# A change to a kernel

A Trainium2 kernel in raw Bass. Each change is traced through the code before it is run; then its result is given, and at the end why.

## The inputs

From the reference program:

~~~python
D_MODEL = 1024
BATCH = 1
SEQ = 1024
DEPTH = 1
N_META = 16
D_MIX = D_MODEL
LRU_WIDTH = D_MIX // 2
LRU_HEADS = 8
LRU_HEAD_DIM = LRU_WIDTH // LRU_HEADS
LRU_CONV = 4
LRU_C = 8.0
MLA_HEADS = 8
QK_NOPE = 64
QK_ROPE = 32
QK_DIM = QK_NOPE + QK_ROPE
V_DIM = (D_MIX - LRU_WIDTH) // MLA_HEADS
Q_LORA = 256
KV_LORA = 128
ROPE_THETA = 10000.0
Q_BLOCK = 128
D_FF = 2816
FFN_CONV = 3
EPS = 1e-6
NEG_INF = -1e30
IN_COLS = 2 * LRU_WIDTH + Q_LORA + KV_LORA + QK_ROPE
kernel_name = "hymba_rglru_mla_convglu_encoder"
_drawn_inputs = setup_inputs
def setup_inputs(seed: int = 0) -> dict:
    key = jax.random.key(seed)
    ks = jax.random.split(key, 32)
    f32 = jnp.float32
    def nrm(k, shape, fan_in):
        return jax.random.normal(k, shape, f32) * (fan_in ** -0.5)
    def gain(k, shape):
        return 1.0 + 0.02 * jax.random.normal(k, shape, f32)
    L = DEPTH
    a0 = jax.random.uniform(ks[10], (L, 2, LRU_WIDTH), f32, 0.9, 0.999)
    return {
        "x": jax.random.normal(ks[0], (BATCH, SEQ, D_MODEL), f32),
        "meta_tokens": jax.random.normal(ks[1], (N_META, D_MODEL), f32),
        "norm_mix_g": gain(ks[2], (L, D_MODEL)),
        "w_in": nrm(ks[3], (L, D_MODEL, IN_COLS), D_MODEL),
        "conv_lru_w": nrm(ks[4], (L, LRU_CONV, LRU_WIDTH), LRU_CONV),
        "conv_lru_b": 0.01 * jax.random.normal(ks[5], (L, LRU_WIDTH), f32),
        "lru_w_a": nrm(ks[6], (L, 2, LRU_HEADS, LRU_HEAD_DIM, LRU_HEAD_DIM), LRU_HEAD_DIM),
        "lru_b_a": 0.1 * jax.random.normal(ks[7], (L, 2, LRU_WIDTH), f32),
        "lru_w_x": nrm(ks[8], (L, 2, LRU_HEADS, LRU_HEAD_DIM, LRU_HEAD_DIM), LRU_HEAD_DIM),
        "lru_b_x": 0.1 * jax.random.normal(ks[9], (L, 2, LRU_WIDTH), f32),
        "lru_lambda": jnp.log(a0) - jnp.log1p(-a0),
        "lru_gate_g": gain(ks[11], (L, LRU_WIDTH)),
        "q_latent_g": gain(ks[12], (L, Q_LORA)),
        "w_uq": nrm(ks[13], (L, Q_LORA, MLA_HEADS * QK_DIM), Q_LORA),
        "kv_latent_g": gain(ks[14], (L, KV_LORA)),
        "w_ukv": nrm(ks[15], (L, KV_LORA, MLA_HEADS * (QK_NOPE + V_DIM)), KV_LORA),
        "q_norm_g": gain(ks[16], (L, QK_DIM)),
        "k_norm_g": gain(ks[17], (L, QK_DIM)),
        "mla_out_g": gain(ks[18], (L, MLA_HEADS * V_DIM)),
        "w_out": nrm(ks[19], (L, D_MIX, D_MODEL), D_MIX),
        "norm_ffn_g": gain(ks[20], (L, D_MODEL)),
        "w_ffn_up": nrm(ks[21], (L, D_MODEL, 2 * D_FF), D_MODEL),
        "conv_ffn_w": nrm(ks[22], (L, FFN_CONV, D_FF), FFN_CONV),
        "conv_ffn_b": 0.01 * jax.random.normal(ks[23], (L, D_FF), f32),
        "w_ffn_down": nrm(ks[24], (L, D_FF, D_MODEL), D_FF),
    }
def setup_inputs(seed=0):
    import zlib
    import numpy as np
    out = dict(_drawn_inputs(seed))
    spreads = {}
    factors = {'lru_b_a': 4.846,
     'lru_b_x': 3.138,
     'lru_gate_g': 5.191,
     'q_latent_g': 5.53,
     'kv_latent_g': 3.043,
     'q_norm_g': 5.045,
     'k_norm_g': 5.48,
     'mla_out_g': 5.512,
     'norm_ffn_g': 5.176,
     'conv_ffn_b': 8.0}
    for name, (base, spread) in spreads.items():
        noise = np.random.default_rng([zlib.crc32(name.encode()), seed]).standard_normal(out[name].shape)
        drawn = base * np.exp(spread * noise) if base else spread * noise
        out[name] = __import__('jax').numpy.asarray(drawn.astype(out[name].dtype))
    for name, factor in factors.items():
        out[name] = (out[name] * factor).astype(out[name].dtype)
    return out
~~~

## The kernel

This version passes the check below. Parts that the changes do not touch are left out, as marked.

~~~python
from contextlib import ExitStack
import numpy as np
import concourse.bass as bass
from concourse import mybir
F32 = mybir.dt.float32
F32R = mybir.dt.float32r
ACT = mybir.ActivationFunctionType
ALU = mybir.AluOpType
AX = mybir.AxisListType
P = 128
D = 1024
KD = D // P
META = 16
SEQ = 1024
T = META + SEQ
XT = SEQ // P
NT = XT + 1
LRU = 512
LF = LRU // P
# ... lines 20 to 22 left out
NOPE, ROPE = 64, 32
# ... lines 24 to 27 left out
NFF = FF // P
# ... lines 29 to 62 left out
def split_products(nc, out, w_h, w_l, x_h, x_l, first, last):
    nc.tensor.matmul(out, w_h, x_h, start=first, stop=False)
    nc.tensor.matmul(out, w_h, x_l, start=False, stop=False)
    return nc.tensor.matmul(out, w_l, x_h, start=False, stop=last)
M_SMALL = 0
M_YL = 1400
M_A = M_YL + LF * T
# ... lines 70 to 93 left out
M_LRU = M_XC1 + T
# ... lines 95 to 102 left out
def front_phase(nc, place, con, yl, qk, v, bank, dram, sem):
# ... lines 104 to 113 left out
    A, X, W = ([place(f"lru_{name}{d}", M_LRU + T * (3 * d + i), (T,)) for d in range(2)]
# ... lines 115 to 144 left out
    half = ROPE // 2
# ... lines 146 to 150 left out
        return LOAD_CH if (kind, f) in (("x", 0), ("c", 0)) else CH
# ... lines 152 to 175 left out
    def wait_read(eng, u):
        if u in act_reads:
            eng.wait_ge(sem["read_act"], act_reads.index(u) + 1)
        else:
            eng.wait_ge(sem["read_dve"], dve_reads.index(u) + 1)
    def last_user(b, n):
        return next((units[m] for m in range(n - 1, -1, -1) if bank_no[m] == b), None)
    LOADS = [(META, 0)] + [(P, META + P * i) for i in range(XT)]
# ... lines 184 to 205 left out
    with nc.Block() as block:
        @block.sync
        def _(sp):
            def load_x(j):
                if j == 0:
                    sp.dma_start(x_meta[0:META], dram["meta_tm"]).then_inc(sem["x_meta_in"], 16)
# ... lines 212 to 214 left out
                sp.dma_start(x_sb[(j - 1) % 4], dram["x_tm"][P * j - P:P * j, :]).then_inc(sem["xt_in"][(j - 1) % 4], 16)
            def load_w(n):
                if n >= 3:
                    wait_tile(sp, tiles[n - 3])
                if tiles[n][0] == "k":
                    sp.dma_start(w_raw[n % 3][:, :, 0:ROPE], dram["w_k"]).then_inc(sem["w_in"][n % 3], 16)
                else:
                    m = n if n < 7 else n - 1
                    sp.dma_start(w_raw[n % 3], dram["w_in"][m]).then_inc(sem["w_in"][n % 3], 16)
            def load_gw(f):
                if f:
                    wait_tile(sp, ("G", f - 1))
                sp.dma_start(gw_raw, dram["gate_w"][f]).then_inc(sem["gw_in"], 16)
            sp.dma_start(par, dram["par"]).then_inc(sem["par_in"], 16)
            sp.dma_start(ident, dram["ident"]).then_inc(sem["ident_in"], 16)
            load_x(0)
            load_x(1)
            sp.dma_start(mix_g, dram["mix_g"].unsqueeze(0).broadcast_to([P, D])).then_inc(sem["mix_g_in"], 16)
# ... lines 233 to 241 left out
            for name in ("gqk", "rope_c", "rope_s"):
                sp.dma_start(con[name], dram[name]).then_inc(sem["con_in"], 16)
# ... lines 244 to 258 left out
            sp.dma_start(uq_raw, dram["w_uq"].rearrange("(k p) n -> p k n", p=P)).then_inc(sem["uq_in"], 16)
            sp.dma_start(ukv_raw, dram["w_ukv"]).then_inc(sem["ukv_in"], 16)
        @block.gpsimd
        def _(pool):
# ... lines 263 to 303 left out
        def _(act):
# ... lines 305 to 312 left out
            def square_x(j):
                n, _ = LOADS[j]
# ... lines 315 to 319 left out
            def std_x(j):
                n, _ = LOADS[j]
# ... lines 322 to 359 left out
            def decay(f, between):
# ... lines 361 to 364 left out
                for d in range(2):
                    nc.scalar.activation(W[d], A[d], ACT.Tanh, bias=p2[d], scale=p2[d]).then_inc(sem["w_tanh"], 1)
# ... lines 367 to 370 left out
                for d in range(2):
                    nc.scalar.activation(A[d], A[d], ACT.Exp, bias=n4[d], scale=n4[d]).then_inc(sem["a_exp"], 1)
# ... lines 373 to 478 left out
        def _(dve):
# ... lines 480 to 488 left out
            def var_x(j):
                n, _ = LOADS[j]
# ... lines 491 to 493 left out
            def scale_x(j):
                n, _ = LOADS[j]
# ... lines 496 to 528 left out
            def low_c(k, c):
                c0, cn = chunk(("c", k, c))
                g = col("q_g", k) if k < 2 else col("kv_g", 0)
                dve.wait_ge(sem["c_hi"], c_units.index(("c", k, c)) + 1)
# ... lines 533 to 556 left out
            def recurrence(f):
# ... lines 558 to 569 left out
                nc.vector.tensor_tensor(yl[:, f, :], yl[:, f, :], W[1], ALU.add).then_inc(sem["lru_sum"], 1)
            def gate_out(f):
                dve.wait_ge(sem["lru_sum"], f + 1)
                wait_read(dve, ("g", f, 2))
                nc.vector.tensor_tensor(yl[:, f, :], yl[:, f, :], gel, ALU.mult).then_inc(sem["y_lru"], 1)
# ... lines 575 to 664 left out
            def sum_q(i):
                st = stat[0:rows(i), i % 2]
                dve.wait_ge(sem["q_squares"], i + 1)
                nc.vector.tensor_reduce(st[:, 16:24], qsq[0:rows(i)], AX.X, ALU.add).then_inc(sem["q_summed"], 1)
            def sum_k(i):
                st = stat[0:rows(i), i % 2]
                dve.wait_ge(sem["k_squares"], i + 1)
                nc.vector.tensor_reduce(st[:, 24:32], ksq[0:rows(i)], AX.X, ALU.add).then_inc(sem["k_summed"], 1)
# ... lines 673 to 710 left out
        def _(pe):
# ... lines 712 to 718 left out
            def transpose_x(j):
                n, _ = LOADS[j]
# ... lines 721 to 740 left out
            def gate_products(f):
                pe.wait_ge(sem["gw_lo"], f + 1)
                pe.wait_ge(sem["xc_lo"], f + 1)
                for u in units_of("G", f):
                    _, _, d, w, c = u
# ... lines 746 to 808 left out
M_YM = M_2
M_ATT = M_YM + (KD // 2) * (SEQ + 2)
SLOTS = NT
STACK = 80
PAIRS = XT // 2
NB = 7
PC = NB * (KD // 2) * P
M_XH = M_YL
M_H = M_XH + PAIRS * PC
M_R1 = M_H + XT * D
M_XL = M_YM + (KD // 2) * (SEQ + 2) - 2 * PC
M_R2 = M_XL + PAIRS * PC
M_WO = M_R1
# ... lines 822 to 829 left out
def attention_out_phase(nc, place, con, qk, v, yl, ym, res_t, x_h, x_l, up_raw, s_h, s_l, halo, bank, dram, sem):
# ... lines 831 to 848 left out
    x_one = place("x_one", M_ATT + 2 * T, (T,))[QK:QK + 2]
    x_all = place("x_all", M_ATT + 4 * T + 2 * T, (T,))[QK:QK + NX]
    x_row = place("x_row", M_ATT + 2 * T, (T,), parts=NX)
    M_Z = at
    assert M_Z % 8 == 0
# ... lines 854 to 857 left out
    def s_ps(g):
        return bank(2 * (g % 2), 2)
    o_ps = bank(4, 2)
# ... lines 861 to 867 left out
    def side_jobs(h, s):
        places = [None] * 4
        for plan, head in [(PREPARE, h + 1), (META_QUERIES, h), (LRU_SUMS, h)]:
            if 0 <= head < HEADS and not (plan is META_QUERIES and h != END) and not (plan is LRU_SUMS and h != END - 2):
                for i, kind in enumerate(plan.get(s, NONE)):
                    if kind:
                        assert places[i] is None
# ... lines 875 to 878 left out
    number = {j: n for n, j in enumerate(jobs)}
# ... lines 880 to 882 left out
    def side_of(j):
        n = number[j]
        return bank([6, 7, 0, 1, 2, 3][n % 6] if n < first else 6 + (n - first) % 2, 1)
# ... lines 886 to 890 left out
    def hi_upto(j):
        return sum(HIGH.get(i[0], 0) for i in jobs[:number[j]])
# ... lines 893 to 895 left out
    gain = {w: con["par"][0:QK, COLS["qk_g"] + i:COLS["qk_g"] + i + 1] for i, w in enumerate("qk")}
# ... lines 897 to 902 left out
    def y_of(h):
        return ym[half_of(h), h // 2, 0:SEQ]
# ... lines 905 to 907 left out
    def recip_row(eng, h):
# ... lines 909 to 911 left out
        eng.dma_start(dram["recip"].rearrange("(a b) -> a b", b=XT), rs).then_inc(sem["recip_row"], 16)
        eng.wait_ge(sem["recip_row"], 16 * (h + 1))
        if h:
            eng.wait_ge(sem["y_mul"], h)
# ... lines 916 to 923 stand in the diff
    raw0 = [place(f"wo_raw0{b}", at + half * b, (half,)) for b in range(3)] + [place("wo_raw07", M_ATT, (half,))]
    at += 3 * half
    y_sq2 = place("y_sq2", M_ATT + 4 * T, (SEQ + 2,))
    yl_h = [place(f"yl_h{b}", at + half * b, (LF, P), F32R) for b in range(2)]; at += 2 * half
    yl_l = [place(f"yl_l{b}", (M_QK, M_WO + KD * half)[b], (LF, P), F32R) for b in range(2)]
# ... lines 929 to 935 stand in the diff
    y_l = [place(f"y_l{b}", at + 2048 * b + 1024, (KD, P), F32R) for b in range(2)]; at += 4096
    hn = [place(f"hn{b}", at + D * b, (D,)) for b in range(2)]; at += 2 * D
    tb = [place(f"tok_sum{b}", at + half * b, (half,)) for b in range(3)]; at += 3 * half
    fg = place("ffn_g", at, (D,)); at += D
# ... lines 940 to 946 stand in the diff
    r_y, ss2, r2 = [stat[:, NT * w:NT * w + NT] for w in range(2)], stat[:, 32:32 + NT], stat[:, 48:48 + NT]
    def out_rows(i):
        return P if i < XT else 2
    def sum_cols(w, i):
        if w:
            return ym_cols(i)
        return slice(2 + P * i, 2 + P * i + P) if i < XT else slice(0, 2)
    def yl_cols(i):
        return slice(META + P * i, META + P * i + P) if i < XT else slice(META - 2, META)
# ... lines 956 to 994 stand in the diff
        return hn[t % 2]
    def hn_source(n):
        p, name = divmod(n, NB)[0], BLOCKS[n % NB]
        a, b = hn
        return {"b11": a[:, 0:half], "b21": a[:, half:], "b22": b[:, half:], "t1": tb[0], "t3": b[:, 0:half],
# ... lines 1000 to 1003 left out
    def block_ps(n):
        return bank(4 + n % 4)
    NBLK = PAIRS * NB
    def blocks_in(t):
        if t < 2:
            return []
        if t > NT - 1:
            return list(range(NBLK - 5, NBLK))
        p, odd = divmod(t - 2, 2)
        if odd:
            return [NB * p + j for j in (2, 3, 4, 5)]
        return ([NB * p - 1] if p else []) + [NB * p, NB * p + 1]
    with nc.Block() as block:
        @block.sync
        def _(sp):
            for h in range(HEADS):
                if h == END:
                    sp.wait_ge(sem["ysum"], 4)
                    for k in range(4):
                        sp.dma_start(raw_of(k), dram["w_out"][P * k:P * k + P, 0:half]).then_inc(sem["wo_a"][k], 16)
# ... lines 1024 to 1028 left out
                if h == END:
                    sp.wait_ge(sem["side_done"], number[("tm", END)] + 1)
                    for i in range(4):
                        sp.dma_start(res_t[:, i, :], dram["x_tm"][P * i:P * i + P, :]).then_inc(sem["res_a"], 16)
                if h:
                    recip_row(sp, h - 1)
            for i in range(4, XT):
                sp.dma_start(res_t[:, i, :], dram["x_tm"][P * i:P * i + P, :]).then_inc(sem["res_b"], 16)
            sp.wait_ge(sem["s_done"], SLOTS * END)
            for k in range(LF, KD):
# ... lines 1039 to 1056 stand in the diff
            def settle(ins):
                sets[0] += 1
                ins.then_inc(sem["b_set"], 1)
# ... lines 1060 to 1068 left out
            for kind, j in ORDER:
                pieces = y_pieces(kind, j)
                for m, (y, high, low_part) in enumerate(pieces):
                    pool.wait_ge(sem["y_hi"], y_count(kind, j) - len(pieces) + m + 1)
                    nc.gpsimd.tensor_tensor(low_part, y, f32(high), ALU.subtract).then_inc(sem["y_lo"], 1)
        @block.scalar
        def _(act):
            def job(j):
# ... lines 1077 to 1106 left out
                      .then_inc(sem["side_read_act"], 1)
                    return
                else:
# ... lines 1110 to 1118 stand in the diff
                k = m % KD
# ... lines 1120 to 1126 stand in the diff
                nc.scalar.activation(sq, y, ACT.Square).then_inc(sem["ysq"], 1)
            def std_y(w):
                act.wait_ge(sem["y_var"], 2 * w + 1)
# ... lines 1130 to 1133 left out
            def out_jobs(h, s):
                if 1 <= h <= LF and s == 0:
                    if h >= 3:
                        act.wait_ge(sem["ysum"], h - 2)
                    square(y_sum if h == 1 else y_sq, yl[:, h - 1, META - 2:])
                if (h, s) == (END - 2, 3):
                    std_y(0)
                if (h, s) == (END - 2, 2):
                    act.wait_ge(sem["side_done"], number[("ys", END - 2)] + 1)
                    act.wait_ge(sem["y_mul"], 4)
                    square(y_sum[:, 0:SEQ], ym[:, 0, 0:SEQ])
                if (h, s) == (END - 2, 4):
                    act.wait_ge(sem["ysum"], 3)
                    square(y_sq[:, 0:SEQ], ym[:, 1, 0:SEQ])
                if h == END - 1 and s >= 5:
                    split_w(s - 5)
                if (h, s) == (END, 1):
                    split_y("L", 0)
                if (h, s) == (END, 2):
                    act.wait_ge(sem["wo_lo"], 4)
                if (h, s) == (END, 3):
                    act.wait_ge(sem["y_mul"], 6)
                    square(y_sq2[:, 0:SEQ], ym[:, 2, 0:SEQ])
                if h == END and s in (2, 4, 5, 7, 8):
                    split_y("L", {2: 1, 4: 2, 5: 3, 7: 4, 8: 5}[s])
# ... lines 1159 to 1192 left out
            for m in range(LF, KD):
                split_w(m)
            split_y("L", 6)
            split_y("L", 7)
# ... lines 1197 to 1219 stand in the diff
                    act.wait_ge(sem["tok_sum"], 4 * p + 4)
                nc.scalar.activation(hn_of(t)[0:n], res(i)[0:n], ACT.Square, accum_out=ss2[0:n, t:t + 1]).then_inc(sem["h_sq"], 1)
            def std_h(t):
                n = out_rows(second[t])
                act.wait_ge(sem["h_var"], t + 1)
                nc.scalar.activation(ss2[0:n, t:t + 1], ss2[0:n, t:t + 1], ACT.Sqrt).then_inc(sem["h_std"], 1)
# ... lines 1226 to 1238 stand in the diff
                square_h(t)
                for n in blocks[1:1 if t == NT - 2 else 3]:
                    high_h(n)
                std_h(t)
                for n in blocks[1 if t == NT - 2 else 3:]:
                    high_h(n)
                if t == 1:
                    act.wait_ge(sem["up_in"][0], 16)
                    nc.scalar.activation(s_h[0], up_raw[:, 0].rearrange("p (k n) -> p k n", k=4), ACT.Copy)\
                      .then_inc(sem["up_hi"], 1)
            act.wait_ge(sem["halo_t"], 1)
            nc.scalar.activation(halo, bank(0)[:, 0:2 * KD].rearrange("p (k n) -> p k n", n=2)[:, :, 1], ACT.Copy)\
              .then_inc(sem["halo_in"], 1)
        @block.vector
        def _(dve):
# ... lines 1254 to 1264 left out
            def split_w(m):
                k = m % KD
                g = par[:, COLS["out_g"] + k:COLS["out_g"] + k + 1]
                dve.wait_ge(sem["wo_hi"], m + 1)
                if m == KD:
                    dve.wait_ge(sem["wo_mm"], XT + 1)
                nc.vector.scalar_tensor_tensor(out=wo(m // KD, k)[1], in0=raw_of(m), scalar=g,
                                               in1=f32(wo(m // KD, k)[0]), op0=ALU.mult, op1=ALU.subtract)\
                  .then_inc(sem["wo_lo"], 1)
            def sum_y(n, squares, sq, k):
                dve.wait_ge(sem["ysq"], squares)
                if n > 1:
                    dve.wait_ge(sem["ysum"], n - 1)
                w = SEQ if n > 3 else SEQ + 2
                nc.vector.tensor_tensor(y_sum[:, 0:w], y_sum[:, 0:w], sq[:, 0:w], ALU.add).then_inc(sem["ysum"], 1)
            def add(u, ps, w, i, c):
                n = out_rows(i)
                cs = slice(half * c, half * c + half)
                nc.vector.scalar_tensor_tensor(out=res(i)[0:n, cs], in0=ps[0:n], scalar=r_y[w][0:n, i:i + 1],
                                               in1=res(i)[0:n, cs], op0=ALU.mult, op1=ALU.add).then_inc(sem["h_done"], 1)
            def add_lru(j):
                dve.wait_ge(sem["wo_mm"], j + 1)
# ... lines 1287 to 1291 left out
            def out_jobs(h, s):
# ... lines 1293 to 1298 left out
                if h == END and s == 0:
                    split_w(0)
                    split_w(1)
                if h == END and s == 1:
                    split_w(2)
                    split_w(3)
                if (h, s) == (END, 4):
                    sum_y(5, 7, y_sq2, 2)
                if (h, s) == (HEADS, 1):
                    split_w(4)
                    split_w(5)
                    add_lru(4)
            def job(j):
# ... lines 1312 to 1329 left out
                elif kind == "am":
                    s3 = side[:, 0:XT * META].rearrange("p (i n) -> p i n", n=META)
                    link(nc.vector.tensor_reduce(mx3[:, 2 * XT:3 * XT], s3, AX.X, ALU.max))
                    wait_read(dve, ("a15", h))
                    ins = nc.vector.tensor_reduce(mx_all, mx3.rearrange("p (c t) -> p t c", c=3), AX.X, ALU.max)
# ... lines 1335 to 1340 left out
                elif kind == "xo":
                    link(nc.vector.tensor_tensor(x_v[0:VD, 1, :], side[0:VD, 0:2 * NX], x_v[0:VD, 0, :], ALU.add))
                    x4 = x_v[0:VD, 1, :].rearrange("p (h w c) -> p h w c", w=2, c=2)
                    for o in range(2):
                        ins = nc.vector.tensor_tensor(ym[VD * o:VD * o + VD, :, SEQ:SEQ + 2], x4[:, o::2, 0],
# ... lines 1346 to 1351 left out
            for h, s in steps:
# ... lines 1353 to 1381 left out
                if h >= 1 and s == (4 if h < HEADS else 2):
                    dve.wait_ge(sem["sums_in"], 16 * h)
                    nc.vector.reciprocal(rs, rs).then_inc(sem["sums_recip"], 1)
                    if h == HEADS:
                        split_w(6)
                        split_w(7)
# ... lines 1388 to 1392 left out
                if h == HEADS - 1 and s == 1:
                    dve.wait_ge(sem["x_in"], 16 * HEADS)
                    x_m = x_v[QK:QK + NX, 3, 0:1]
                    link(nc.vector.tensor_reduce(x_m, x_all, AX.X, ALU.max))
                    nc.vector.tensor_scalar(x_m, x_m, -SCALE, None, ALU.mult).then_inc(sem["x_max"], 1)
                if h == HEADS - 1 and s == 3:
                    dve.wait_ge(sem["x_exp"], 1)
                    link(nc.vector.tensor_reduce(x_v[0:NX, 3, 1:2], x_row, AX.X, ALU.add))
                    link(nc.vector.reciprocal(x_v[0:NX, 3, 2:3], x_v[0:NX, 3, 1:2]))
                    nc.vector.tensor_scalar(x_row, x_row, x_v[0:NX, 3, 2:3], None, ALU.mult).then_inc(sem["x_prob"], 1)
                out_jobs(h, s)
# ... lines 1404 to 1431 stand in the diff
                nc.vector.tensor_scalar(ss2[0:n, t:t + 1], ss2[0:n, t:t + 1], 1.0 / D, EPS, ALU.mult, ALU.add)\
                  .then_inc(sem["h_var"], 1)
            def normalise(t):
                i = second[t]
                n = out_rows(i)
# ... lines 1437 to 1440 left out
            def token_sums(p):
# ... lines 1442 to 1445 left out
                nc.vector.tensor_tensor(tb[0], b[:, 0:half], a[:, 0:half], ALU.subtract).then_inc(sem["tok_sum"], 1)
                dve.wait_ge(sem["tok_sum"], 4 * p + 1)
                nc.vector.tensor_tensor(b[:, 0:half], b[:, half:], b[:, 0:half], ALU.subtract).then_inc(sem["tok_sum"], 1)
                nc.vector.tensor_tensor(tb[1], b[:, half:], tb[0], ALU.subtract).then_inc(sem["tok_sum"], 1)
                dve.wait_ge(sem["tok_sum"], 4 * p + 3)
                nc.vector.tensor_tensor(tb[2], a[:, half:], tb[1], ALU.subtract).then_inc(sem["tok_sum"], 1)
            def low_h(n):
                dve.wait_ge(sem["hn_hi"], n + 1)
# ... lines 1454 to 1465 stand in the diff
                var_h(t)
# ... lines 1467 to 1472 stand in the diff
                    low_h(n)
                if t == 1:
                    dve.wait_ge(sem["up_hi"], 1)
                    nc.vector.tensor_tensor(s_l[0], up_raw[:, 0].rearrange("p (k n) -> p k n", k=4), f32(s_h[0]),
                                            ALU.subtract).then_inc(sem["up_lo"], 1)
        @block.tensor
        def _(pe):
            def tile_of(i):
                return slice(P * i, P * i + P) if i < XT else slice(SEQ, T)
            def job(j):
# ... lines 1483 to 1506 left out
                elif kind == "ys":
                    pe.wait_ge(sem["ysum"], 3)
                    ins = sums_y(0, side)
# ... lines 1510 to 1530 left out
            def meta_pv(m):
                side = side_of(("xo", HEADS - 1))
                if m == 0:
                    wait_read(pe, ("xt", HEADS - 1))
                    pe.wait_ge(sem["h_done"], 2)
# ... lines 1536 to 1540 left out
            def sums_y(w, ps):
                for j in range(NT):
                    ins = nc.tensor.matmul(ps[0:out_rows(j), 2 * j:2 * j + 2], y_sum[:, sum_cols(w, j)], ones[:, 0:2],
                                           start=True, stop=True)
                return ins
            def lru_products(j, k):
                if k == 0:
                    pe.wait_ge(sem["y_lo"], y_count("L", j))
# ... lines 1549 to 1554 left out
                    else:
                        pe.wait_ge(sem["h_done"], {1: 1, 3: 3, 4: 4, 6: 5, 7: 6}[j])
                if j == 0:
                    pe.wait_ge(sem["wo_lo"], k + 1)
                yh, y_lo = split_of("L", j)
                ins = split_products(nc, lru_bank(j), yh[:, k, :], y_lo[:, k, :], *wo(0, k), k == 0, k == LF - 1)
                if k == LF - 1:
                    ins.then_inc(sem["wo_mm"], 1)
# ... lines 1563 to 1615 left out
                    if 0 <= g - 2 < G:
                        pv(g - 2, c)
                    place_job(h, s, js, 2 + c)
# ... lines 1619 to 1647 stand in the diff
                    pe.wait_ge(sem["hn"], 2 * p + (1 if b < 2 else 2))
                else:
                    pe.wait_ge(sem["tok_sum"], 4 * p + b - 2)
# ... lines 1651 to 1679 stand in the diff
            pe.wait_ge(sem["h_done"], 4 * NT)
            for k in range(KD):
                ins = nc.tensor.transpose(bank(0)[:, 2 * k:2 * k + 2], hn_of(NT - 1)[0:2, P * k:P * k + P], ident[0:2, 0:2])
            ins.then_inc(sem["halo_t"], 1)
def ffn_phase(nc, place, con, h, x_h, x_l, up_raw, s_h, s_l, halo, bank, dram, out, sem):
    at = M_R2 + 3072
# ... lines 1686 to 1702 left out
    assert at <= WORDS and M_R1 + 1544 <= M_XL, at
    up_first = [place(f"up_first{e}", M_R2 + 3072 + 2560 + (2 * D + 2 * SEQ) * e + 2 * D, (SEQ,)) for e in range(2)]
# ... lines 1705 to 1707 left out
    GROUPS = NFF // 2
    NU = 2 * XT
    raw = [up_raw[:, b].rearrange("p (k n) -> p k n", k=4) for b in range(4)]
# ... lines 1711 to 1722 left out
    def acc(j, a):
        b = PRODUCTS[j][2]
        return bank(a if b == 0 else b)
# ... lines 1726 to 1745 left out
    def over_groups(eng, first, steady, last):
        first(0)
        with eng.Fori(1, GROUPS - 1) as g:
            steady(g)
        last(GROUPS - 1)
    with nc.Block() as block:
        @block.sync
        def _(sp):
            def load(n, b):
                sp.dma_start(up_raw[:, b], dram["w_up"][bass.ds(n, 1), b].rearrange("o p n -> p (o n)"))\
                  .then_inc(sem["up_in"][b], 16)
# ... lines 1757 to 1778 left out
            for n in range(NU):
                i, c = TILES[n // 2], n % 2
                sp.wait_ge(sem["dn_read"], reads(GROUPS - 1, n + 1))
# ... lines 1782 to 1785 left out
        def _(pool):
# ... lines 1787 to 1793 left out
        def _(act):
# ... lines 1795 to 1798 left out
            def raw_in(b, g, a):
                act.wait_ge(sem["up_in"][b], 32 * g + 16 * a + 16)
# ... lines 1801 to 1839 left out
            def tap(g, m):
                ready(act, "acc_dve", dve_reads(g, 0, E12))
                if m == 0:
                    ready(act, "a_lo", 4 * g)
                    act.wait_ge(sem["halo_mm"], g + 1)
                    for e in range(2):
                        nc.scalar.activation(gs[e][:, 1:2], bank(1)[:, 2 * e:2 * e + 1], ACT.Copy).then_inc(sem["halo_in"], 1)
# ... lines 1847 to 1905 left out
        def _(dve):
# ... lines 1907 to 1917 left out
            def sum_s1(g, a):
                ready(dve, "pr_mm", products(g, a, P5 - 7))
                for b in (A21, A22):
                    dve.wait_ge(sem["up_in"][b], 32 * g + 16 * a + 16)
# ... lines 1922 to 1949 left out
            def halo_part(g, c):
                if c == 0:
                    if not isinstance(g, int) or g:
                        dve.wait_ge(sem["halo_mm"], g)
                    dve.wait_ge(sem["up_in"][A11], 32 * g + 16)
                    dve.wait_ge(sem["up_in"][A21], 32 * g + 16)
                else:
                    dve.wait_ge(sem["up_in"][A12], 32 * g + 16)
                    dve.wait_ge(sem["up_in"][A22], 32 * g + 16)
                blocks = up_raw.rearrange("p (m c) n -> p m c n", c=2)[:, :, c, :]
# ... lines 1960 to 1992 left out
            def add_down(g, n):
# ... lines 1994 to 1998 left out
                nc.vector.tensor_tensor(r, bank(4 + n % 4), r, ALU.add).then_inc(sem["dn_read"], 1)
# ... lines 2000 to 2081 left out
        def _(pe):
# ... lines 2083 to 2158 left out
def build(nc, dram, out):
    with ExitStack() as ctx:
        place = Place(nc)
        con = constants(place)
        sem = {n: ctx.enter_context(nc.semaphore(n)) for n in SEMS}
        sem["xt_in"] = [ctx.enter_context(nc.semaphore(f"xt_in{b}")) for b in range(4)]
        sem["wo_a"] = [ctx.enter_context(nc.semaphore(f"wo_a{b}")) for b in range(4)]
        sem["wo_in"] = [ctx.enter_context(nc.semaphore(f"wo_in{b}")) for b in range(4)]
        sem["up_in"] = [ctx.enter_context(nc.semaphore(f"up_in{b}")) for b in range(4)]
# ... lines 2168 to 2170 left out
        def bank(b, n=1):
            return all_banks[:, 512 * b:512 * (b + n)]
        yl = place("y_lru", M_YL, (LF, T))
        qk = place("qk", M_QK, (NT, 2 * HEADS * QK))
        v = place("v", M_V, (NT, HEADS * VW), F32R)
        front_phase(nc, place, con, yl, qk, v, bank, dram, sem)
        ym = place("y_mla", M_YM, (KD // 2, SEQ + 2))
        h = place("h", M_H, (XT, D))
        x_h, x_l, up_raw, s_h, s_l = norm_maps(place)
        halo = place("halo", con["late"], (KD,))
        attention_out_phase(nc, place, con, qk, v, yl, ym, h, x_h, x_l, up_raw, s_h, s_l, halo, bank, dram, sem)
        ffn_phase(nc, place, con, h, x_h, x_l, up_raw, s_h, s_l, halo, bank, dram, out, sem)
# ... lines 2183 to 2231 left out
def kernel(**inputs):
# ... lines 2233 to 2235 left out
    arrays, dram = {}, {}
    for name, a in _pack(inputs).items():
        arrays[f"in_{name}"] = a
        dram[name] = nc.dram_tensor(f"in_{name}", a.shape, mybir.dt.from_np(a.dtype), kind="ExternalInput").ap()
    dram["recip"] = nc.dram_tensor("recip", (SEQ,), F32, kind="Internal").ap()
# ... lines 2241 to 2244 left out
~~~

## The check

Each version is built for the chip and then run in the instruction-level simulator with its race detector on. The run must end, and the outputs must be finite and agree with the reference within bounds. A version can fail by a data race, a semaphore race, a deadlock, NaN or inf, wrong values, a read of memory that it has not written, or a refusal by the build. The simulator fills memory that was never written with NaN and refuses most reads of bytes that still belong to an earlier tile.

## Change 1, to the kernel above

~~~diff
--- before.py
+++ after.py
@@ -916,8 +916,12 @@
         eng.dma_start(rb, dram["recip"].unsqueeze(0).broadcast_to([VD, SEQ])).then_inc(sem["recip_in"], 16)
     half = D // 2
     wo_l1 = place("wo_l1", M_WO, (KD, half), F32R)
-    wo_h0 = [place("wo_h0_lru", M_WO, (LF, half), F32R), place("wo_h0_mla", M_A, (LF, half), F32R)]
-    wo_l0 = [place("wo_l0_lru", M_WO + LF * half, (LF, half), F32R), place("wo_l0_mla", M_A + LF * half, (LF, half), F32R)]
+    wo_h0 = [place(f"wo_h0{k}", M_WO + half * k, (half,), F32R) for k in range(LF)] +\
+            [place(f"wo_h0{LF + k}", M_A + half * k, (half,), F32R) for k in range(LF)]
+    wo_l0 = [place(f"wo_l0{k}", M_WO + half * (LF + k), (half,), F32R) for k in range(LF)] +\
+            [place(f"wo_l0{LF}", M_A + half * LF, (half,), F32R)] +\
+            [place(f"wo_l0{LF + k}", M_R2 + half * k, (half,), F32R) for k in range(1, LF)]
+    assert M_A + half * (LF + 1) <= M_XH + 2 * PC
     at = M_Z
     y_sum = place("y_sum", at, (SEQ + 2,)); at += 1032
     y_sq = place("y_sq", at, (SEQ + 2,))
@@ -929,7 +933,7 @@
     raw03 = place("wo_raw03", at - half, (half,))
     y_sqx = place("y_sqx", M_QK + half, (LF, 2))
     assert at <= WORDS and M_WO + (KD + 1) * half <= M_2 and M_QK + half + 8 <= M_H
-    raw1 = [place(f"wo_raw1{b}", M_ATT + (T if b < 2 else 3 * T) + half * (b % 2), (half,)) for b in range(4)]
+    raw1 = [place(f"wo_raw1{b}", M_ATT + (1, 3, 5, 6)[b // 2] * T + half * (b % 2), (half,)) for b in range(KD)]
     at = M_R2 + 3072
     wo_h1 = place("wo_h1", at, (KD, half), F32R); at += KD * half
     y_h = [place(f"y_h{b}", at + 2048 * b, (KD, P), F32R) for b in range(2)]
@@ -940,7 +944,7 @@
     hm = place("h_meta", at, (D,), parts=2); at += D
     assert at <= WORDS
     def wo(c, k):
-        return (wo_h1[:, k, :], wo_l1[:, k, :]) if c else (wo_h0[k // LF][:, k % LF, :], wo_l0[k // LF][:, k % LF, :])
+        return (wo_h1[:, k, :], wo_l1[:, k, :]) if c else (wo_h0[k], wo_l0[k])
     ymeta_h, ymeta_l = (place(f"y_meta_{n}", con["late"] + 304 + 16 * b, (KD, 2), F32R) for b, n in enumerate("hl"))
     par, ones = con["par"], con["ones"]
     stat = con["stat"].rearrange("p a b -> p (a b)")
@@ -956,39 +960,37 @@
     def ym_cols(i):
         return slice(P * i, P * i + P) if i < XT else slice(SEQ, SEQ + 2)
     second = [i for p in range(PAIRS - 1, -1, -1) for i in (p, p + PAIRS)] + [XT]
-    ORDER = [("L", j) for j in range(XT)] + [("X", 0)] + [("M", j) for j in range(XT)] +\
-            [("P", j) for j in range(XT)]
+    ORDER = [("L", j) for j in range(XT)] + [("X", 0)] + [("T", t) for t in range(XT)]
+    GROUPS = [("M", 0), ("M", 1), ("A", 0), ("B", 0), ("A", 1), ("B", 1)]
+    for t in range(2, NT):
+        GROUPS += {6: [("M", 6), ("M", 7), ("M", XT)], 7: [], XT: []}.get(t, [("M", t)]) + [("A", t), ("B", t)]
     def y_count(kind, j):
         n = ORDER.index((kind, j)) + 1
-        return n + len([1 for k, _ in ORDER[:n] if k in "XP"])
-    Y_ALL = y_count("P", XT - 1)
-    FIRST = 2 * XT + 2
+        return n + len([1 for k, _ in ORDER[:n] if k in "XT"])
+    def upto(kind, t):
+        return XT + 1 + GROUPS.index((kind, t)) + 1
+    Y_ALL = y_count("T", XT - 1)
+    ALL = XT + 1 + len(GROUPS)
     def split_of(kind, j):
         if kind == "L":
             return yl_h[j % 2], yl_l[j % 2]
         if kind == "X" or j == XT:
             return ymeta_h, ymeta_l
-        if kind == "M":
-            return y_h[j % 2][:, LF:, :], y_l[j % 2][:, LF:, :]
         return y_h[j % 2], y_l[j % 2]
     def y_pieces(kind, j):
-        i = second[j] if kind == "P" else XT if kind == "X" else j
+        i = {"L": j, "X": XT, "T": second[j]}[kind]
         n = out_rows(i)
         yh, y_lo = split_of(kind, j)
         if kind == "L":
             return [(yl[:, :, yl_cols(i)], yh[:, :, 0:n], y_lo[:, :, 0:n])]
-        if kind == "M":
-            return [(ym[:, :, ym_cols(i)], yh[:, :, 0:n], y_lo[:, :, 0:n])]
-        return [(yl[:, :, yl_cols(i)], yh[:, 0:LF, 0:n], y_lo[:, 0:LF, 0:n]),
-                (ym[:, :, ym_cols(i)], yh[:, LF:, 0:n], y_lo[:, LF:, 0:n])]
+        return [(ym[:, :, ym_cols(i)], yh[:, LF:, 0:n], y_lo[:, LF:, 0:n]),
+                (yl[:, :, yl_cols(i)], yh[:, 0:LF, 0:n], y_lo[:, 0:LF, 0:n])]
     side_x, side_y = side_of(("xt", END)), side_of(("xo", END))
     L_SLOT = {3: 0, 4: 1, 6: 2, 7: 3}
     def lru_bank(j):
         return side_y if j in (0, 1, 5, 7) else side_x
-    def pair_of(u):
-        return 2 * (u % 2)
     def raw_of(m):
-        return raw03 if m == 3 else raw0[m % 4] if m < KD else raw1[m % 4]
+        return raw03 if m == 3 else raw0[m % 4] if m < KD else raw1[m - KD]
     def res(i):
         return res_t[:, i, :] if i < XT else hm
     def hn_of(t):
@@ -1039,18 +1041,20 @@
                 sp.wait_ge(sem["wo_lo"], k - LF + 1)
                 sp.dma_start(raw0[k % 4], dram["w_out"][P * k:P * k + P, 0:half]).then_inc(sem["wo_a"][k % 4], 16)
             sp.wait_ge(sem["s_done"], G)
-            for k in range(4):
+            for k in range(LF):
                 sp.dma_start(raw1[k], dram["w_out"][P * k:P * k + P, half:]).then_inc(sem["wo_in"][k], 16)
             recip_row(sp, END)
             sp.wait_ge(sem["wo_mm"], XT)
             sp.wait_ge(sem["wo_lo"], KD)
+            for k in range(LF, KD):
+                sp.dma_start(raw1[k], dram["w_out"][P * k:P * k + P, half:]).then_inc(sem["wo_a"][k - LF], 16)
             sp.dma_start(hm, dram["meta_tm"][META - 2:META, :]).then_inc(sem["res_in"], 16)
             sp.dma_start(fg, dram["ffn_g"]).then_inc(sem["res_in"], 16)
-            for b in range(4):
+            sp.wait_ge(sem["wo_lo"], 2 * KD)
+            sp.dma_start(up_raw[:, 0, :], dram["w_up"][0, 0]).then_inc(sem["up_in"][0], 16)
+            sp.wait_ge(sem["wo_mm"], upto("M", XT))
+            for b in range(1, 4):
                 sp.dma_start(up_raw[:, b, :], dram["w_up"][0, b]).then_inc(sem["up_in"][b], 16)
-            for k in range(4, KD):
-                sp.wait_ge(sem["wo_lo"], KD + k - 3)
-                sp.dma_start(raw1[k % 4], dram["w_out"][P * k:P * k + P, half:]).then_inc(sem["wo_in"][k % 4], 16)
         @block.gpsimd
         def _(pool):
             sets = [0]
@@ -1110,9 +1114,8 @@
                     return
                 ins.then_inc(sem["side_hi"], 1)
             def split_y(kind, j):
-                before_it = {"L": j - 1, "M": XT + j, "X": 0, "P": 2 * XT + j + (j > 1)}[kind]
-                if j >= 2 or kind == "P":
-                    act.wait_ge(sem["wo_mm"], before_it)
+                if j >= 2:
+                    act.wait_ge(sem["wo_mm"], j - 1 if kind == "L" else upto("B", j - 2))
                 for y, high, _ in y_pieces(kind, j):
                     nc.scalar.activation(high, y, ACT.Copy).then_inc(sem["y_hi"], 1)
             def split_w(m):
@@ -1120,7 +1123,7 @@
                 if m < KD:
                     act.wait_ge(sem["wo_a"][k % 4], 16 * (k // 4 + 1))
                 else:
-                    act.wait_ge(sem["wo_in"][k % 4], 16 * (k // 4 + 1))
+                    act.wait_ge(sem["wo_in" if k < LF else "wo_a"][k % LF], 16 if k < LF else 48)
                 g = par[:, COLS["out_g"] + k:COLS["out_g"] + k + 1]
                 nc.scalar.activation(wo(m // KD, k)[0], raw_of(m), ACT.Copy, scale=g).then_inc(sem["wo_hi"], 1)
             def square(sq, y):
@@ -1197,23 +1200,20 @@
             wait_read(act, ("xo", END))
             split_y("X", 0)
             square(y_sqx, ym[:, :, SEQ:])
+            for k in range(LF):
+                split_w(KD + k)
             act.wait_ge(sem["y_mul"], HEADS)
-            split_y("M", 0)
+            split_y("T", 0)
             act.wait_ge(sem["ysum"], 5)
             square(y_sq2[:, 0:SEQ], ym[:, 3, 0:SEQ])
-            split_y("M", 1)
-            split_w(KD)
-            split_w(KD + 1)
+            split_y("T", 1)
+            for k in range(LF, KD):
+                split_w(KD + k)
             std_y(1)
-            for j in range(2, XT):
-                split_y("M", j)
-                split_w(KD + j)
-            split_y("P", 0)
-            split_y("P", 1)
             def square_h(t):
                 i = second[t]
                 n = out_rows(i)
-                act.wait_ge(sem["h_done"], 2 * (NT + t) + 2)
+                act.wait_ge(sem["h_done"], upto("B", t))
                 if t >= 2:
                     p = t // 2 - 1
                     act.wait_ge(sem["hn_t"], NB * p + (5 if t % 2 else 2))
@@ -1226,13 +1226,14 @@
             def high_h(n):
                 act.wait_ge(sem["hn_t"], n + 1)
                 if n == 0:
-                    act.wait_ge(sem["wo_mm"], FIRST)
+                    act.wait_ge(sem["wo_mm"], XT + 1)
                 if n == 2 * NB:
                     act.wait_ge(sem["y_lo"], Y_ALL)
+                    act.wait_ge(sem["wo_mm"], upto("M", XT))
                 nc.scalar.activation(piece(x_h, n), block_ps(n), ACT.Copy).then_inc(sem["hn_hi"], 1)
             for t in range(NT):
                 if t + 2 < XT:
-                    split_y("P", t + 2)
+                    split_y("T", t + 2)
                 blocks = blocks_in(t + 1)
                 for n in blocks[0:1]:
                     high_h(n)
@@ -1404,28 +1405,22 @@
             add_lru(7)
             sum_y(6, 9, y_sq2, 3)
             nc.vector.tensor_reduce(y_sum[:, SEQ:], y_sqx.rearrange("p k c -> p c k"), AX.X, ALU.add).then_inc(sem["ysum"], 1)
-            split_w(KD)
+            for k in range(LF):
+                split_w(KD + k)
             dve.wait_ge(sem["yss_mm"], 1)
             var_y(1, side_x).then_inc(sem["y_var"], 1)
-            split_w(KD + 1)
+            split_w(KD + LF)
             recip_y(1)
-            dve.wait_ge(sem["h_done"], XT)
-            for j in range(XT):
-                dve.wait_ge(sem["wo_mm"], XT + j + 2)
-                add(j, bank(j % 4), 1, j, 0)
-                if j >= 2:
-                    split_w(KD + j)
+            for k in range(LF + 1, KD):
+                split_w(KD + k)
             dve.wait_ge(sem["res_in"], 32)
-            dve.wait_ge(sem["wo_mm"], FIRST)
-            for w in range(2):
-                add(XT, bank(4 + w), w, XT, 0)
-                dve.wait_ge(sem["h_done"], 2 * XT + w + 1)
-            def add_groups(u):
-                i = second[u - NT]
-                dve.wait_ge(sem["wo_mm"], FIRST + u - NT + 1)
-                for w in range(2):
-                    add(u, bank(pair_of(u) + w), w, i, 1)
-                    dve.wait_ge(sem["h_done"], 2 * u + w + 1)
+            dve.wait_ge(sem["wo_mm"], XT + 1)
+            add(XT, bank(4), 0, XT, 0)
+            def add_group(kind, t):
+                c, w = (0, 1) if kind == "M" else (1, 0) if kind == "A" else (1, 1)
+                dve.wait_ge(sem["wo_mm"], upto(kind, t))
+                dve.wait_ge(sem["h_done"], upto("A", t) if kind == "B" else XT + 1)
+                add(0, bank(GROUPS.index((kind, t)) % 4), w, second[t], c)
             def var_h(t):
                 n = out_rows(second[t])
                 dve.wait_ge(sem["h_sq"], t + 1)
@@ -1454,12 +1449,14 @@
                 if n == 2 * NB:
                     dve.wait_ge(sem["y_lo"], Y_ALL)
                 if n == 3 * NB:
-                    dve.wait_ge(sem["wo_mm"], FIRST + NT)
+                    dve.wait_ge(sem["wo_mm"], ALL)
                 nc.vector.tensor_tensor(piece(x_l, n), block_ps(n), f32(piece(x_h, n)), ALU.subtract)\
                   .then_inc(sem["hn_lo"], 1)
             for t in range(NT):
                 blocks = blocks_in(t + 1)
-                add_groups(NT + t)
+                for kind, u in GROUPS[GROUPS.index(("B", t - 1)) + 1 if t else 0:GROUPS.index(("B", t)) + 1]:
+                    if (kind, u) != ("M", 6):
+                        add_group(kind, u)
                 early = 1 if t == NT - 2 else 2
                 for n in blocks[0:early]:
                     low_h(n)
@@ -1467,6 +1464,8 @@
                 for n in blocks[early:3 if early == 2 else 1]:
                     low_h(n)
                 normalise(t)
+                if t == 5:
+                    add_group("M", 6)
                 if t % 2:
                     token_sums(t // 2)
                 for n in blocks[3 if early == 2 else 1:]:
@@ -1619,29 +1618,11 @@
             for j in range(4, XT):
                 for k in range(LF):
                     lru_products(j, k)
-            def meta_products(w):
-                for k in range(LF * w, LF * w + LF):
-                    ins = split_products(nc, bank(4 + w)[0:2], ymeta_h[:, k, :], ymeta_l[:, k, :], *wo(0, k),
-                                         k % LF == 0, k % LF == LF - 1)
-                ins.then_inc(sem["wo_mm"], 1)
             pe.wait_ge(sem["y_lo"], y_count("X", 0))
             pe.wait_ge(sem["o_read"], HEADS)
-            meta_products(0)
-            for j in range(XT):
-                pe.wait_ge(sem["y_lo"], y_count("M", j))
-                if j >= 4:
-                    pe.wait_ge(sem["h_done"], XT + j - 3)
-                yh, y_lo = split_of("M", j)
-                for k in range(LF):
-                    if j == 0:
-                        pe.wait_ge(sem["wo_lo"], LF + k + 1)
-                    ins = split_products(nc, bank(j % 4), yh[:, k, :], y_lo[:, k, :], *wo(0, LF + k), k == 0, k == LF - 1)
-                ins.then_inc(sem["wo_mm"], 1)
-                if j == 0:
-                    pe.wait_ge(sem["ysum"], 7)
-                    pe.wait_ge(sem["h_done"], 7)
-                    sums_y(1, side_x).then_inc(sem["yss_mm"], 1)
-            meta_products(1)
+            for k in range(LF):
+                ins = split_products(nc, bank(4)[0:2], ymeta_h[:, k, :], ymeta_l[:, k, :], *wo(0, k), k == 0, k == LF - 1)
+            ins.then_inc(sem["wo_mm"], 1)
             def transpose_block(n):
                 p, b = divmod(n, NB)
                 if BLOCKS[b][0] == "b":
@@ -1651,29 +1632,33 @@
                 if n >= 4:
                     pe.wait_ge(sem["hn_lo"], n - 3)
                 else:
-                    pe.wait_ge(sem["h_done"], 2 * NT)
+                    pe.wait_ge(sem["h_done"], XT + 1)
                 x = hn_source(n)
                 for k in range(4):
                     ins = nc.tensor.transpose(block_ps(n)[:, P * k:P * k + P], x[:, P * k:P * k + P], ident)
                 ins.then_inc(sem["hn_t"], 1)
-            for t, i in enumerate(second):
-                u = NT + t
-                n = out_rows(i)
-                yh, y_lo = split_of("P", t)
+            for q, (kind, t) in enumerate(GROUPS):
+                n = out_rows(second[t])
+                c, w = (0, 1) if kind == "M" else (1, 0) if kind == "A" else (1, 1)
+                yh, y_lo = split_of("T", t)
                 if t < XT:
-                    pe.wait_ge(sem["y_lo"], y_count("P", t))
-                pe.wait_ge(sem["h_done"], 2 * (u - 1) if t > 1 else 2 * XT - 2 * t)
-                blocks = blocks_in(t)
-                for k in range(KD):
+                    pe.wait_ge(sem["y_lo"], y_count("T", t) - (kind == "M"))
+                if q >= 4:
+                    pe.wait_ge(sem["h_done"], XT + 1 + q - 3)
+                blocks = [] if kind == "M" else blocks_in(t)[2 * w:2 * w + 2]
+                for k in range(LF):
                     if t == 0:
-                        pe.wait_ge(sem["wo_lo"], KD + k + 1)
-                    w = k // LF
-                    ins = split_products(nc, bank(pair_of(u) + w)[0:n], yh[:, k, 0:n], y_lo[:, k, 0:n], *wo(1, k),
-                                         k % LF == 0, k % LF == LF - 1)
-                    if k == KD - 1:
+                        pe.wait_ge(sem["wo_lo"], KD * c + LF * w + k + 1)
+                    ins = split_products(nc, bank(q % 4)[0:n], yh[:, LF * w + k, 0:n], y_lo[:, LF * w + k, 0:n],
+                                         *wo(c, LF * w + k), k == 0, k == LF - 1)
+                    if k == LF - 1:
                         ins.then_inc(sem["wo_mm"], 1)
                     if k % 2 and k // 2 < len(blocks):
                         transpose_block(blocks[k // 2])
+                if q == 0:
+                    pe.wait_ge(sem["ysum"], 7)
+                    pe.wait_ge(sem["h_done"], 7)
+                    sums_y(1, side_x).then_inc(sem["yss_mm"], 1)
             for n in blocks_in(NT):
                 transpose_block(n)
             pe.wait_ge(sem["hn"], NT)
~~~

### Trace

1. Hunks in order.
 - `wo_h0`/`wo_l0` become per-k tiles; `wo_l0[5..7]` move to `M_R2 + half * k`.
 - `raw1` grows from 4 to 8 tiles, and `wo` indexes the lists.
 - `ORDER` drops "M"/"P" for "T"; `GROUPS`, `upto`, `ALL` are new; `y_pieces` yields the ym piece first.
 - SP: `raw1[4..7]` load on `wo_a` (48); `up_raw` 0 waits `wo_lo` 16, and 1..3 wait `upto("M", XT)`.
 - ACT: `split_y` waits `upto("B", j - 2)`; the `split_w` calls move earlier; `high_h` and `square_h` thresholds change.
 - DVE: the M loop and `add_groups` are replaced by `add_group`; ("M", 6) is added inside trip t == 5.
 - PE: one meta product, then 27 groups over banks `q % 4`, with transposes spread over A and B.

2. `GROUPS` by hand. 0 M0, 1 M1, 2 A0, 3 B0, 4 A1, 5 B1; 6-8 M2 A2 B2; 9-11 t=3; 12-14 t=4; 15-17 M5 A5 B5; 18 M6, 19 M7, 20 M8, 21 A6, 22 B6, 23 A7, 24 B7, 25 A8, 26 B8. That is 27 entries, so `ALL` = 9 + 27 = 36. `h_done`: 8 LRU adds, 1 meta add, 27 groups, total 36, equal to the final `4 * NT`. The counts agree.

3. Split counts. `y_count("X", 0)` = 9 + 1 = 10 and `y_count("T", 0)` = 10 + 2 = 12. M waits 11, which covers the ym piece, now listed first; A and B wait 12. Pool walks the same `y_pieces`, so the thresholds name the right pieces. Buffer `y_h[j % 2]` is rewritten for T2 only after `upto("B", 0)`, and B0 is the last reader of T0.

4. Space of the new weight tiles. `M_A` = 1400 + 4160 = 5560; `wo_l0[4]` ends at 5560 + 2560 = 8120, below `M_XH + 2 * PC` = 8568. ACT's `high_h(14)` waits `upto("M", XT)` = 30, after which no product reads `wo(0, 4..7)`. `M_R2` = `M_ATT` + 7168, so `wo_l0[5..7]` occupy `M_ATT` + 7680..9216. Placement of `up_raw` there is left out; the 512-word tiles fit the SP wait on 30 for b = 1..3. What attention keeps in that range is also left out, so the range cannot be proved free.

5. `raw1`. Tiles 4..7 sit at `M_ATT` + 5200..6224 and 6240..7264. `y_sq2` ends at `M_ATT` + 4160 + 1026 = 5186, clear of them. The tail of `raw1[7]` passes `M_R2` by 96 words, and the SP wait on `wo_lo` 16 precedes the `up_raw` 0 load. The `wo_a` loads to 48 are issued only after `wo_lo` 8, when the waits for 32 have passed. No mixed increments remain.

6. `wo_l1` lies over the LRU half of `wo_h0`/`wo_l0`. DVE's `split_w(8)` keeps `wait_ge(sem["wo_mm"], XT + 1)`, and 9 is now the single meta product, the last reader of `wo(0, 0..3)`. M groups read only k = 4..7. That order holds because matmuls complete in program order, as the Trainium skill's TensorE page states.

7. Start of the chain. PE M0 needs `wo_lo` 5..8 and `y_lo` 11; ACT reaches `split_y("T", 0)` after `split_w(8..11)`, which need only `wo_in`. DVE reaches its `yss_mm` wait after `split_w(8..11)`, which need `wo_mm` 9, earlier than M0 on PE. `std_y(1)` follows `split_w(12..15)` on ACT, fed by SP after `wo_mm` 8 and `wo_lo` 8. No cycle here.

8. PSUM reuse. Group q uses bank `q % 4` and for q >= 4 waits `h_done` >= 9 + q - 3, meaning group q - 4 has been added. q = 4 waits 10 (M0 added), q = 14 waits 20 (A3 added, index 10), q = 26 waits 32 (B6 added, index 22). Each wait guards exactly its own bank. Removal of the old `2 * (u - 1)` wait leaves no bank unguarded.

9. Middle trip, DVE t = 3: M3, A3, B3 are added, then `blocks_in(4)` = [6, 7, 8]; `low_h(6)`, `low_h(7)`, `var_h(3)`, `low_h(8)`. Block 8 is transposed inside B4 (q = 14), which needs A3 added. A3 was added at the top of the same trip, so the trip proceeds.

10. Trip t = 5 has an add moved out of its slice. Could DVE need a transpose whose group needs M6 added? The slice at t = 5 runs from B4 + 1 to B5: indices 15, 16, 17 only. `blocks_in(6)`: divmod(4, 2) = (2, 0), giving [13, 14, 15]. `early` = 2, so the DVE order is M5, A5, B5, `low_h(13)`, `low_h(14)`, `var_h(5)`, then `blocks[2:3]`, that is `low_h(15)`, then `normalise(5)`, and only then `add_group("M", 6)`.

11. Where block 15 is transposed. PE takes `blocks_in(t)[2 * w:2 * w + 2]`: A6 (w = 0) carries 13 and 14, and B6 (w = 1) carries 15, after its k = 1 product. B6 is q = 22 and first executes `pe.wait_ge(sem["h_done"], XT + 1 + q - 3)` = 28. `h_done` counts 9 plus groups 0..18 at 28, so index 18, M6, must have been added. After B5 it stands at 9 + 18 = 27.

12. Following the cycle: `low_h(15)` waits `hn_hi` 16; ACT's `high_h(15)` waits `hn_t` 16; PE's `transpose_block(15)` stands behind the wait for `h_done` 28; the 28th increment is DVE's M6 add, behind `low_h(15)` in DVE's own program. Could anything else raise `h_done`? Its total of 36 is fully used by the listed adds. Could block 15 come earlier on PE? It is issued only there, and PE reads its stream in order. The cycle is independent of timing.

13. Does execution get that far? M7 needs T7, split by ACT at t = 5 after `upto("B", 5)`; M8 needs index 16 added; A6 needs B5 added. All are available, so A6 runs and blocks 13 and 14 pass, `high_h(14)` finding `wo_mm` 30 and `y_lo` complete. `var_h(5)` is served by ACT's `square_h(5)` after B5. The stop is at B6.

14. Remaining places: t = 7 uses `early` = 1; `low_h(21)` waits `ALL` = 36, and B8 needs B6 added and block 22's `hn_lo` 19, supplied at t = 6. That tail would be free of a cycle if reached.

15. Weighing. The possible overlap of step 4 is unproved. Steps 10 to 12 give a cycle among DVE, ACT and PE met on every schedule, since M6 and B6 share bank 2 and the add is placed after `low_h(15)`. The forecast is that the run hangs at group B6.

Verdict before the run: it deadlocks (chance of passing: 4 in 100).

### Result

The version deadlocked.

~~~text
DeadlockException: Deadlock detected!
simulate(): machine quiescent with 23 timeline(s) still parked — deadlock:
  core 0 I-3730: parked on SemWait { wait: SyncWait { sync_type: semaphore, id: 206, ant_name: Some("hn_t"), wait_mode: sem_ge_imm, wait_value: Some(16), wait_reg: None }, receive_overhead_ns: 8 }
  core 0 I-4713: parked on SemWait { wait: SyncWait { sync_type: semaphore, id: 207, ant_name: Some("hn_hi"), wait_mode: sem_ge_imm, wait_value: Some(16), wait_reg: None }, receive_overhead_ns: 7 }
  core 0 I-7356: parked on SemWait { wait: SyncWait { sync_type: semaphore, id: 201, ant_name: Some("h_done"), wait_mode: sem_ge_imm, wait_value: Some(28), wait_reg: None }, receive_overhead_ns: 29 }
[cut]
~~~

## Trying a fix

Steps 10 to 12 found this cycle: DVE's `low_h(15)` is parked on `hn_hi` 16, ACT's `high_h(15)` on `hn_t` 16, and PE's B6 on `h_done` 28. The last count is the M6 add, which must precede `low_h(15)`.

~~~diff
--- before.py
+++ after.py
@@ -1462,9 +1462,9 @@
                     low_h(n)
                 var_h(t)
+                if t == 5:
+                    add_group("M", 6)
                 for n in blocks[early:3 if early == 2 else 1]:
                     low_h(n)
                 normalise(t)
-                if t == 5:
-                    add_group("M", 6)
                 if t % 2:
                     token_sums(t // 2)
~~~

M6 needs only `h_done` 24 and the split of T6, so its add can run before `low_h(15)`. It gives B6 its 28, block 15 is transposed, and the trip ends. The order of adds, and so every count up to 36, is unchanged. Hand-tracing trips 6 to 8 finds no second cycle. The remaining risk is memory reuse after B6, which the first run never reached, and the left-out placements. Chance of passing: 83 in 100.

The patched version passed the check.

The pass confirms the cure: the M6 add no longer waits behind `low_h(15)`, and no count was loosened. It does not show how a chip behaves, as the patched version was not run on one. The patch gives up only the placing of that add behind `low_h(15)` and `normalise(5)`. The top of trip 5, before `low_h(13)`, would also serve by the printed waits, but no run tried it.

## Why change 1 failed

The rule comes from the code: each engine's program waits in order, so an add must not stand behind work that needs that same add. Before the change `add_groups(NT + t)` opened each trip, ahead of every `low_h` in it. A chip would hang too (not run), since no hardware order breaks a cycle of semaphore waits; the Trainium skill's debugging page lists unsatisfiable waits as a cause of hangs.

The trace in hindsight. The forecast was right, by the real cause; steps 10 to 12 decided it and hold. Step 11's "first executes" passes over the `y_lo` wait that stands before the `h_done` wait in B6, but A6 had already met that same `y_lo` count.

Step 4 left the range of `wo_l0[5..7]` open because lines were left out. The patched version keeps those placements and passed, so no fault of that kind shows up in the simulator. Step 14's claim about the tail at `t = 7` is consistent with that pass. Step 13, that execution reaches B6, is borne out by the parked wait on `h_done`.

To carry over. When an add that frees a PSUM bank is moved later in one engine's program, find the group that reuses the bank and its wait for that add. List what the tensor engine's program issues after that wait, products and transposes alike. Then check that no wait on any of it, direct or through another engine, stands before the moved add.
